# A change to a kernel

A Trainium2 kernel in raw Bass. Each change is traced through the code before it is run; then its result is given, and at the end why.

## The inputs

From the reference program:

~~~python
D_MODEL = 2048
BATCH = 1
SEQ = 256
DEPTH = 1
HEAD_DIM = 128
N_ATT_HEADS = 8
N_KV_GROUPS = 2
HEADS_PER_GROUP = N_ATT_HEADS // N_KV_GROUPS
ATT_WIDTH = N_ATT_HEADS * HEAD_DIM
KV_WIDTH = N_KV_GROUPS * HEAD_DIM
N_CONV_GROUPS = 8
CONV_WIDTH = N_CONV_GROUPS * HEAD_DIM
MIX_WIDTH = ATT_WIDTH + CONV_WIDTH
N_MIX_GROUPS = N_ATT_HEADS + N_CONV_GROUPS
N_BRANCH = 3
CMP_BLOCK = 32
CMP_STRIDE = 16
CMP_HIDDEN = 512
SLC_BLOCK = 64
N_SELECT = 16
WINDOW = 512
Q_BLOCK = 128
CONV_K = 3
PEER_HEADS = 8
N_KEYS = 128
N_EXPERTS = N_KEYS * N_KEYS
PEER_QDIM = 256
PEER_HALF = PEER_QDIM // 2
PEER_TOPK = 16
TOKEN_CHUNK = 128
ALPHA = (2.0 * DEPTH) ** 0.25
BETA = (8.0 * DEPTH) ** -0.25
LN_EPS = 1e-5
RMS_EPS = 1e-6
NEG_INF = -1e30
FORCE_BONUS = 1e4
SPLIT_SIZES = (ATT_WIDTH, KV_WIDTH, KV_WIDTH, KV_WIDTH, KV_WIDTH, KV_WIDTH, KV_WIDTH,
               N_ATT_HEADS * N_BRANCH, CONV_WIDTH, CONV_WIDTH, CONV_WIDTH)
IN_WIDTH = sum(SPLIT_SIZES)
def setup_inputs(seed: int = 0) -> dict:
    key = jax.random.key(seed)
    ks = jax.random.split(key, 24)
    L, D = DEPTH, D_MODEL
    nrm = lambda k, shape, sc: jax.random.normal(k, shape, jnp.float32) * sc
    col_scale = np.concatenate([
        np.ones(ATT_WIDTH), np.ones(KV_WIDTH), np.full(KV_WIDTH, BETA), np.ones(KV_WIDTH),
        np.full(KV_WIDTH, BETA), np.ones(KV_WIDTH), np.full(KV_WIDTH, BETA),
        np.ones(N_ATT_HEADS * N_BRANCH), np.full(CONV_WIDTH, BETA), np.ones(CONV_WIDTH),
        np.ones(CONV_WIDTH)]).astype(np.float32)
    return {
        'x': nrm(ks[0], (BATCH, SEQ, D), 1.0),
        'w_in': nrm(ks[1], (L, D, IN_WIDTH), D ** -0.5) * jnp.asarray(col_scale),
        'cmp_k_pos': nrm(ks[2], (L, CMP_BLOCK, HEAD_DIM), 0.1),
        'cmp_k_w1': nrm(ks[3], (L, CMP_BLOCK * HEAD_DIM, CMP_HIDDEN), (CMP_BLOCK * HEAD_DIM) ** -0.5),
        'cmp_k_b1': nrm(ks[4], (L, CMP_HIDDEN), 0.01),
        'cmp_k_w2': nrm(ks[5], (L, CMP_HIDDEN, HEAD_DIM), CMP_HIDDEN ** -0.5),
        'cmp_v_pos': nrm(ks[6], (L, CMP_BLOCK, HEAD_DIM), 0.1),
        'cmp_v_w1': nrm(ks[7], (L, CMP_BLOCK * HEAD_DIM, CMP_HIDDEN), (CMP_BLOCK * HEAD_DIM) ** -0.5),
        'cmp_v_b1': nrm(ks[8], (L, CMP_HIDDEN), 0.01),
        'cmp_v_w2': nrm(ks[9], (L, CMP_HIDDEN, HEAD_DIM), CMP_HIDDEN ** -0.5),
        'conv_w': nrm(ks[10], (L, CONV_K, CONV_WIDTH), 0.5),
        'head_norm_g': 1.0 + nrm(ks[11], (L, MIX_WIDTH), 0.02),
        'w_out': nrm(ks[12], (L, MIX_WIDTH, D), BETA * MIX_WIDTH ** -0.5),
        'ln1_g': 1.0 + nrm(ks[13], (L, D), 0.02),
        'ln1_b': nrm(ks[14], (L, D), 0.01),
        'w_query': nrm(ks[15], (L, D, PEER_HEADS * PEER_QDIM), D ** -0.5),
        'sub_keys': nrm(ks[16], (L, PEER_HEADS, 2, N_KEYS, PEER_HALF), PEER_HALF ** -0.5),
        'expert_u': nrm(ks[17], (L, N_EXPERTS, D), D ** -0.5),
        'expert_v': nrm(ks[18], (L, N_EXPERTS, D), BETA),
        'ln2_g': 1.0 + nrm(ks[19], (L, D), 0.02),
        'ln2_b': nrm(ks[20], (L, D), 0.01),
    }
def setup_inputs(seed=0):
    import zlib
    import numpy as np
    out = dict(_drawn_inputs(seed))
    spreads = {}
    factors = {'cmp_k_pos': 3.051, 'cmp_k_b1': 31.207, 'cmp_v_b1': 2.96, 'ln2_g': 8.508, 'ln2_b': 16.746}
    for name, (base, spread) in spreads.items():
        noise = np.random.default_rng([zlib.crc32(name.encode()), seed]).standard_normal(out[name].shape)
        drawn = base * np.exp(spread * noise) if base else spread * noise
        out[name] = __import__('jax').numpy.asarray(drawn.astype(out[name].dtype))
    for name, factor in factors.items():
        out[name] = (out[name] * factor).astype(out[name].dtype)
    return out
~~~

## The kernel

This version passes the check below. Parts that the changes do not touch are left out, as marked.

~~~python
import concourse.bass as bass
from concourse import mybir
F32 = mybir.dt.float32
F32R = mybir.dt.float32r
BF16 = mybir.dt.bfloat16
U32 = mybir.dt.uint32
ALU = mybir.AluOpType
ACT = mybir.ActivationFunctionType
AX = mybir.AxisListType
P = 128
D = 2048
SEQ = 256
KC = D // P
HD = 128
NH, NG = 8, 2
R = NH // NG
ATT_W = NH * HD
CONV_W = 1024
KV0 = ATT_W
GATE0 = KV0 + 6 * 256
U0 = GATE0 + 3 * NH
B0 = U0 + CONV_W
C0 = B0 + CONV_W
NCMP = (SEQ - 32) // 16 + 1
CHID = 512
NKEY = 128
TOPK = 16
NU = 16
RU = 8
RV = 7
AHEAD = 4
EARLY_V = 4
PH = 8
V0_PICKS = TOPK * PH
PE_PICKS = V0_PICKS + TOPK
RD = 6
FD = 40
FA = 24
ROWS = (NKEY - FD) * NKEY
LEAD = 3
G_TOK = 8
NG_T = P // G_TOK
PICKS = (P, P - TOPK)
IDS_AT = {(0, 4): 1, (8, 9): 10, (9, 1): 11, (9, 9): 12, (10, 1): 13, (10, 9): 14, (11, 1): 15}
IDS_AT.update({(n, 1): n + 1 for n in range(1, 9)})
HOT0_AT = {180 + 5 * b // 2: b for b in range(NG_T)}
HOT1_AT = {15 * TOPK + 4 + 4 * b // 3: b for b in range(9)}
HTW = SEQ + 2
TCOL = (slice(0, P), slice(P + 2, SEQ + 2))
JOBS = [(0, (0,)), (1, (0,)), (0, (1,)), (1, (1,))] + [(h, (0, 1)) for h in range(2, PH)]
QBANK = (4, 2)
SBANK = (7, 6)
ALPHA = 2.0 ** 0.25
SCALE = HD ** -0.5
LN_EPS = 1e-5
RMS_EPS = 1e-6
MASKED = 1e30
SLOPES = [2.0 ** (-8.0 * (h + 1) / NH) for h in range(NH)]
RING = 6
TILES = 22
KORD = [[0, 1, 2, 3, 8, 9, 10, 11, 4, 5, 6, 7, 12, 13, 14, 15]] + [list(range(KC))] * 3
def item_table():
    order = [("T", t, c) for t in range(2) for c in range(8)]
    for t in range(2, 10):
        for c in range(8):
            order += [("C", 8 * (t - 2) + c), ("T", t, c)]
    order += [("T", t, c) for t in range(10, TILES) for c in range(8)]
    order += [("O", j, i) for j in range(4) for i in range(KC)]
    return order
ORDER = item_table()
ITEM = {key: n for n, key in enumerate(ORDER)}
N_ITEMS = len(ORDER)
def T(t, c):
    return ITEM["T", t, c]
def C(q):
    return ITEM["C", q]
def O(j, i):
    return ITEM["O", j, i]
def done(t):
    return T(t, 7) + 1
def chunk_end(n):
    return T(n // 2, 4 * (n % 2) + 3) + 1 if n < 2 * TILES else O((n - 2 * TILES) // 4, 4 * (n % 4) + 3) + 1
def chunk_loads(n):
    return n // 4 + (n % 4 >= 2)
def kind_of(t):
    return ("c", "c", "K", "V", "Q", "Q", "C", "U", "B", "C", "U", "B", "K", "V", "Q", "Q", "C", "U", "B", "C", "U", "B")[t]
def evicted(t):
    act_tiles = [i for i in range(TILES) if kind_of(i) in "KVQC"]
    dve_tiles = [i for i in range(TILES) if kind_of(i) in "cUB"]
    return ("acc_act", act_tiles.index(t) + 1) if t in act_tiles else ("acc_dve", dve_tiles.index(t) + 1)
TAP_AT = {7: ((8, 2), (8, 3), (8, 4)), 10: ((12, 0), (12, 2), (12, 3)), 17: ((19, 0), (19, 2), (19, 3)),
          20: ((21, 5), (21, 6), (21, 7))}
def build(nc, x, w_in, cmp_k_pos, cmp_k_w1, cmp_k_b1, cmp_k_w2, cmp_v_pos, cmp_v_w1, cmp_v_b1, cmp_v_w2,
# ... lines 94 to 103 left out
    def at(name, shape, dt, offset=None):
        n = 2 if dt is BF16 else 4
        for s in shape[1:]:
            n *= s
        if offset is None:
            offset, top[0] = top[0], top[0] + (n + 31) // 32 * 32
        assert offset + n <= nc.sbuf_usable_end, name
        return nc.alloc_sbuf_tensor_at(name, shape, dt, offset=offset)
    K = 1024
# ... lines 113 to 127 left out
    def tmp(name, shape, dt=F32):
        n = 4
        for s in shape[1:]:
            n *= s
        t = at(name, shape, dt, pos[0])
        pos[0] += (n + 31) // 32 * 32
        assert pos[0] <= oc + 112 * K, name
        return t
# ... lines 136 to 186 left out
    wq_ring = [at(f"wq_ring{i}", [P, 4, 4, 512], F32, (oc + 64 * K, oc + 32 * K)[i]) for i in range(2)]
    scores = at("scores", [P, 16, 2, NKEY], F32, oc + 112 * K)
    rpos = [oc + 104 * K]
    def rtmp(name, shape, dt=F32):
        n = 4
        for s in shape[1:]:
            n *= s
        t = at(name, shape, dt, rpos[0])
        rpos[0] += (n + 31) // 32 * 32
        assert rpos[0] <= oc + 112 * K, name
        return t
    rs2 = rtmp("rs2", [P, 2, NKEY])
    t_val = rtmp("t_val", [P, 2, TOPK])
    t_idx = rtmp("t_idx", [P, 2, TOPK], U32)
# ... lines 201 to 206 left out
    eq = rtmp("eq", [P, 2, TOPK, 16])
    gb = rtmp("gb", [2, 2, 2 * NKEY])
    o_lo = top[0]
    w_lo = at("w_lo", [P, RING, 512], F32R)
    eid = at("eid", [P, NU, TOPK], U32, o_lo)
    b_val = at("b_val", [P, NU, TOPK], F32, o_lo + 1 * K)
    b_id = at("b_id", [P, 2, NU, TOPK], F32, o_lo + 2 * K)
    u_dot = at("u_dot", [P, NU, TOPK], F32, o_lo + 4 * K)
    gate = at("gate", [P, NU, TOPK], F32, o_lo + 5 * K)
# ... lines 216 to 254 left out
    psum_all = nc.alloc_psum_tensor("psum_all", [P, 8, 512], F32)
    bank = [psum_all[:, i, :] for i in range(8)]
# ... lines 257 to 266 left out
    S = {n: nc.alloc_semaphore(n) for n in names}
    s_w = [nc.alloc_semaphore(f"s_w{i}") for i in range(4)]
    s_x = [nc.alloc_semaphore(f"s_x{i}") for i in range(4)]
    s_wh = [nc.alloc_semaphore(f"s_wh{i}") for i in range(4)]
    s_w1 = [nc.alloc_semaphore(f"s_w1_{i}") for i in range(5)]
    s_wa = [nc.alloc_semaphore(f"s_wa{i}") for i in range(4)]
    s_wb = [nc.alloc_semaphore(f"s_wb{i}") for i in range(4)]
    s_u = [nc.alloc_semaphore(f"s_u{i}") for i in range(RU)]
    s_v = [nc.alloc_semaphore(f"s_v{i}") for i in range(RV)]
    s_d = [nc.alloc_semaphore(f"s_d{i}") for i in range(RD)]
    def bview(i, *shape):
        n = 1
        for s in shape:
            n *= s
        names_ = "abc"[:len(shape)]
        if len(shape) == 1:
            return bank[i][:, 0:n]
        return bank[i][:, 0:n].rearrange("p (%s) -> p %s" % (" ".join(names_), " ".join(names_)),
                                         **dict(zip(names_, shape)))
    def raw_item(n):
        key = ORDER[n]
        if key[0] == "C":
            return w1_ring[:, key[1] // 2 % 5, key[1] % 2, :]
        if key[0] == "O":
            return wo_ring[:, key[2] // 4, key[2] % 4, :]
        t, c = key[1:]
        return w_ring[:, (2 * t + c // 4) % 4, 2 * (c % 4):2 * (c % 4) + 2, :].rearrange("p k c -> p (k c)")
    def same_bank_before(n):
        before = [m for m in range(n) if JOBS[m][0] % 2 == JOBS[n][0] % 2]
        return before[-1] + 1 if before else 0
    def gb_count(n):
        return sum(1 for h, ts in JOBS[:n + 1] if 0 in ts)
    def query_done(n):
        h, ts = JOBS[n]
        if h % 2 and 1 in ts:
            return "wq_used", 2 * h + 2
        return "q_mm", sum(1 for g, us in JOBS[:n + 1] if not (g % 2 and 1 in us))
# ... lines 304 to 306 left out
    def _(sp):
        def load_x(q):
            sp.dma_start(xh[:, :, 512 * q:512 * q + 512], x_v[:, :, 512 * q:512 * q + 512]).then_inc(s_x[q], 16)
        def load_tile(n):
# ... lines 311 to 315 left out
            if kind in "KV":
                for b in range(2):
                    sp.dma_start(w_ring[:, n % 4, :, 128 * b:128 * b + 128], kv_v["KV".index(kind), g, b][:, rows, :]
                                 ).then_inc(s_w[n % 4], 16)
                return
            col = KV0 + 256 * t if t < 2 else (0, 0, 0, 256, C0, U0, B0, C0 + 256, U0 + 256, B0 + 256)[(t - 2) % 10] + 512 * g
            for m in range(2):
                sp.dma_start(w_ring[:, n % 4, 4 * m:4 * m + 4, :], win_v[:, 8 * hh + 4 * m:8 * hh + 4 * m + 4, col:col + 256]
# ... lines 324 to 331 left out
        def load_wq(j, q):
            for n in range(2):
                sp.dma_start(wq_ring[j % 2][:, q, 2 * n:2 * n + 2, :],
                             wq_v[:, 4 * q + 2 * n:4 * q + 2 * n + 2, 512 * j:512 * j + 512]
                             ).then_inc((s_wa, s_wb)[j % 2][q], 16)
# ... lines 337 to 354 left out
        for j in range(2, 4):
            for q in range(4):
                sp.wait_ge(S["wq_used"], 4 * (j - 2) + q + 1)
                load_wq(j, q)
        for f in range(FD):
            if f < RD:
                sp.wait_ge(S["dots_done"], TOPK * NU - RU + f + 1)
            else:
                sp.wait_ge(S["dense_used"], f - RD + 1)
            first = ROWS + NKEY * f
            sp.dma_start(u_slot[f % RD][:, :], expert_v[0][first:first + NKEY, :]).then_inc(s_d[f % RD], 16)
        for row, src in ((ln2g_sb, ln2_g), (ln2b_sb, ln2_b)):
            sp.dma_start(row[:, :], src.partition_broadcast(P).rearrange("p a d -> p (a d)")
# ... lines 368 to 375 left out
    def _(pool):
# ... lines 377 to 404 left out
        kw = dict(allow_small_or_imprecise_dtypes=True)
        nc.gpsimd.iota(iota_key[:, :], [[1, NKEY]], base=0, channel_multiplier=0, **kw)
        nc.gpsimd.iota(iota_row[:, :], [[1, FD]], base=NKEY - FD, channel_multiplier=0, **kw)
        nc.gpsimd.iota(dist1[:, :], [[-1, 256]], base=128, channel_multiplier=1, **kw)
        nc.gpsimd.iota(dist0[:, :], [[-1, 128]], base=0, channel_multiplier=1, **kw)
# ... lines 410 to 423 left out
        def load_w1(i):
            if i >= 5:
                pool.wait_ge(S["lo_done"], C(2 * (i - 5) + 1) + 1)
            pool.dma_start(w1_ring[:, i % 5, :, :], w1_v[i // 16][:, 2 * (i % 16):2 * (i % 16) + 2, :]
                           ).then_inc(s_w1[i % 5], 16)
# ... lines 429 to 443 left out
        def gather_u(n, k):
            m = TOPK * n + k
            if k == 0:
                pool.wait_ge(S["ids_ok"], n + 2 if n else 1)
            if m == 8:
                pool.wait_ge(S["ids_ok"], 2)
            if 2 <= m <= 6:
                pool.wait_ge(S["t1_mm"], min(m - 1, 4))
            if m >= RU:
                pool.wait_ge(S["dots_done"], m - RU + 1)
            nc.gpsimd.indirect_dma_start(out=u_slot[m % RU][:, :], out_offset=None, in_=expert_u[0],
                                         in_offset=bass.IndirectOffsetOnAxis(ap=eid[:, n, k:k + 1], axis=0)
                                         ).then_inc(s_u[m % RU], 16)
        def gather_v(n, k):
            m = TOPK * n + k
            if m == 0:
                pool.wait_ge(S["wq_used"], 12)
            if m == EARLY_V:
                pool.wait_ge(S["wq_used"], 16)
            if RV <= m < PE_PICKS + RV:
                pool.wait_ge(S["v_used"], m - RV + 1)
            if m >= PE_PICKS + RV:
                pool.wait_ge(S["v_dve"], m - RV - PE_PICKS + 1)
            src = bass.IndirectOffsetOnAxis(ap=eid[:, n, k:k + 1], axis=0)
            if n < NU - 1:
                nc.gpsimd.indirect_dma_start(out=v_slot[m % RV][:, :], out_offset=None, in_=expert_v[0], in_offset=src,
                                             bounds_check=ROWS - 1, oob_is_err=False).then_inc(s_v[m % RV], 16)
            else:
                nc.gpsimd.indirect_dma_start(out=v_slot[m % RV][:, :], out_offset=None, in_=expert_v[0], in_offset=src
                                             ).then_inc(s_v[m % RV], 16)
        for m in range(TOPK * AHEAD):
            gather_u(m // TOPK, m % TOPK)
            if m == TOPK * AHEAD - 9:
                for k in range(EARLY_V):
                    gather_v(0, k)
        sent = TOPK * AHEAD
        for m in range(EARLY_V, TOPK * NU):
            while sent < min(TOPK * NU, TOPK * AHEAD + (m + 1) * 5 // 4):
                gather_u(sent // TOPK, sent % TOPK)
                sent += 1
            if m == PE_PICKS:
                while sent < TOPK * NU:
                    gather_u(sent // TOPK, sent % TOPK)
                    sent += 1
            gather_v(m // TOPK, m % TOPK)
    @block.tensor
    def _(pe):
        def t_slot(t, c):
# ... lines 492 to 494 left out
            for kk in range(2):
                k = 2 * c + kk
                for b in range(2):
                    o = bank[t % 2][:, 256 * b:256 * b + 256]
                    half = slice(128 * b, 128 * b + 128)
                    if kind_of(t) != "V":
                        w = slice(256 * kk + 128 * b, 256 * kk + 128 * b + 128)
                        pairs = ((w_hi[:, r, w], act_hi[:, k, :]), (w_hi[:, r, w], act_lo[:, k, :]),
                                 (w_lo[:, r, w], act_hi[:, k, :]))
                    else:
                        w = slice(256 * kk, 256 * kk + 256)
                        pairs = ((act_hi[:, k, half], w_hi[:, r, w]), (act_hi[:, k, half], w_lo[:, r, w]),
# ... lines 507 to 511 left out
        def transpose_unit(u):
            if u % 2 == 0:
                pe.wait_ge(s_x[u // 2], 16)
            if u >= 4:
                pe.wait_ge(S["tr_lo"], u - 3)
            for kk in range(2):
                for t in range(2):
                    col = 128 * (2 * u + kk)
                    ins = nc.tensor.transpose(bank[4 + u % 4][:, 256 * kk + 128 * t:256 * kk + 128 * t + 128],
                                              xh[:, t, col:col + 128], ident[:, :])
            ins.then_inc(S["tr_done"], 1)
# ... lines 523 to 536 left out
        def hid_sum(kv):
            pe.wait_ge(S["hraw_ok"], kv + 1)
            nc.tensor.matmul(bank[(2, 4)[kv]][0:30, :], ident[0:62, 32:62], hraw[0:62, kv, :], start=False, stop=True,
                             skip_group_check=True).then_inc(S["hsum_mm"], 1)
        def hid_transposes():
            pe.wait_ge(S["hid_ready"], 2)
            for kv in range(2):
                for m in range(4):
                    o = bank[5][:, 128 * kv + 32 * m:128 * kv + 32 * m + 30]
                    ins = nc.tensor.transpose(o, hid[0:30, kv, 128 * m:128 * m + 128], ident[0:30, 0:30])
            ins.then_inc(S["hidT_mm"], 1)
        def compressed():
            pe.wait_ge(S["hidT_ok"], 1)
            pe.wait_ge(S["s_cw2"], 32)
            for m in range(4):
                nc.tensor.matmul(bank[6][:, 0:30], w2[:, 0, m, :], hidT[:, 0, m, 0:30], start=(m == 0), stop=(m == 3))
            for g in range(NG):
                for m in range(4):
                    ins = nc.tensor.matmul(bank[7][0:NCMP, 128 * g:128 * g + 128], hidT[:, 1, m, 15 * g:15 * g + 15],
                                           w2[:, 1, m, :], start=(m == 0), stop=(m == 3))
            ins.then_inc(S["cmp_mm"], 1)
        def gate_logits():
            pe.wait_ge(S["gw_ready"], 1)
            for k in range(KC):
                nc.tensor.matmul(bank[3][0:56, 0:SEQ], gw_hl[:, k, 0:56], act_hi[:, k, :], start=(k == 0), stop=False,
                                 skip_group_check=True)
                ins = nc.tensor.matmul(bank[3][0:24, 0:SEQ], gw_hl[:, k, 0:24], act_lo[:, k, :], start=False,
                                       stop=(k == KC - 1), skip_group_check=True)
            ins.then_inc(S["gate_mm"], 1)
        def gate_transposes():
            pe.wait_ge(S["graw_ok"], 1)
            for t in range(2):
                ins = nc.tensor.transpose(bank[7][:, 64 * t:64 * t + 56], g_raw[0:56, 128 * t:128 * t + 128], ident[0:56, 0:56])
            ins.then_inc(S["gateT_mm"], 1)
# ... lines 571 to 588 left out
        def transpose_probs(g, r):
            pe.wait_ge(S["probs_ready"], R * g + r + 1)
            for b in range(2):
                for c in range(2):
                    nc.tensor.transpose(bank[4][:, 256 * b + 128 * c:256 * b + 128 * c + 128],
                                        sc1[:, b, 128 * c:128 * c + 128], ident[:, :])
            for b in range(2):
                nc.tensor.transpose(bank[5][:, 128 * b:128 * b + 128], sc0[:, b, :], ident[:, :])
            for t in range(2):
                ins = nc.tensor.transpose(bank[5][0:16, 256 + 128 * t:384 + 128 * t], scc[:, t, :], ident[:, :])
            ins.then_inc(S["pt_done"], 1)
# ... lines 600 to 613 left out
        def mean_square(n, ready):
            pe.wait_ge(S["squared"], ready)
            nc.tensor.matmul(bank[2 + n][:, :], ones[:, :], sq[:, 2 * n:2 * n + 2, :].rearrange("p a t -> p (a t)"),
                             start=True, stop=True).then_inc(S["norm_mm"], 1)
        def out_item(j, i):
            n = O(j, i)
            k = KORD[j][i]
            acc = (6, 0)[j % 2]
            pe.wait_ge(S["lo_done"], n + 1)
            for b in range(2 if j < 3 else 1):
                half = slice(128 * b, 128 * b + 128)
                for m, (st, mv) in enumerate(((mix_hi, w_hi), (mix_hi, w_lo), (mix_lo, w_hi))):
                    ins = nc.tensor.matmul(bank[acc + b][:, :], st[:, k, half], mv[:, n % RING, :], start=(i == 0 and m == 0),
                                           stop=(i == KC - 1 and m == 2))
            ins.then_inc(S["slot_used"], 1)
        def t1_item(i):
            ins = nc.tensor.matmul(bank[1][:, :], mixr[:, i, :], wo_ring[:, i // 4, i % 4, :], start=(i == 0),
                                   stop=(i == KC - 1))
            if i % 4 == 3:
                ins.then_inc(S["t1_mm"], 1)
        def transpose_row(t, k0, k1, b):
            for k in range(k0, k1):
                ins = nc.tensor.transpose(bank[b][:, 128 * (k - k0):128 * (k - k0) + 128],
                                          xh[:, t, 128 * k:128 * k + 128], ident[:, :])
            ins.then_inc(S["yt_mm"], 1)
# ... lines 639 to 652 left out
        def scores_of(n):
            h, ts = JOBS[n]
            b = h % 2
            pe.wait_ge(S["qp_ok"], n + 1)
            if 0 in ts:
                for c in range(2):
                    ins = nc.tensor.matmul(bank[QBANK[b] + c][0:2, 384:512], qp[:, b, c, P:P + 2], skT[:, 2 * h + c, :],
                                           start=True, stop=True, skip_group_check=True)
                ins.then_inc(S["gb_mm"], 1)
            if same_bank_before(n):
                pe.wait_ge(S["score_ok"], same_bank_before(n))
            for t in ts:
                for c in range(2):
                    nc.tensor.matmul(bank[SBANK[b]][:, 256 * t + 128 * c:256 * t + 128 * c + 128], qp[:, b, c, TCOL[t]],
                                     skT[:, 2 * h + c, :], start=(t == ts[0] and c == 0), stop=False,
                                     skip_group_check=True)
            pe.wait_ge(S["gb_ok"], gb_count(n))
            pe.wait_ge(S["stT_ok"], 2 if 1 in ts else 1)
            for t in ts:
                ins = nc.tensor.matmul(bank[SBANK[b]][:, 256 * t:256 * t + 256], stT[0:2, t, :], gb[0:2, b, :],
                                       start=False, stop=True, skip_group_check=True)
            ins.then_inc(S["score_mm"], 1)
        pe.wait_ge(S["s_ident"], 1)
        units = (4, 4, 6, 6, 8, 8, 8, 8)
        for c in range(8):
            for u in range(units[c - 1] if c else 0, units[c]):
                transpose_unit(u)
            pe.wait_ge(S["tr_lo"], c + 1)
# ... lines 681 to 720 left out
        for j in range(4):
# ... lines 722 to 724 left out
            elif j == 1:
                for t in (20, 21):
                    pe.wait_ge(S[evicted(t)[0]], evicted(t)[1])
            else:
                pe.wait_ge(S["acc_dve"], 2 + 4 * NG + j - 1)
            if j == 1:
# ... lines 731 to 775 left out
        def transpose_stats(t, b):
            pe.wait_ge(S["std_ok"], t + 1)
            pe.wait_ge(S["mean_ok"], t + 1)
            nc.tensor.transpose(bank[b][0:2, 0:P], st2[:, t, :], ident[:, :]).then_inc(S["st_mm"], 1)
# ... lines 780 to 789 left out
        transpose_row(1, 4, 8, 1)
        pe.wait_ge(S["hT_act"], 2)
        transpose_row(1, 8, 12, 0)
        pe.wait_ge(S["hT_act"], 3)
        transpose_row(1, 12, 16, 1)
        pe.wait_ge(S["hT_act"], 4)
        transpose_stats(1, 0)
        pe.wait_ge(S["hT_act"], 5)
        for n in range(2, len(JOBS)):
            pe.wait_ge(S["qp_ok"], same_bank_before(n))
            pe.wait_ge(S["gb_ok"], gb_count(same_bank_before(n) - 1))
            for c in range(2):
                for k in range(KC):
                    query_mm(n, c, k)
                if c == 0 and n > 2:
                    scores_of(n - 1)
        scores_of(len(JOBS) - 1)
        def pick_transposes(t):
            pe.wait_ge(S["coef_ok"], (PH, NU - 1)[t])
            n = PICKS[t]
            units = slice(PH * t, PH * t + n // TOPK)
            for i, src in enumerate((b_id[:, 0, units, :], b_id[:, 1, units, :], b_val[:, units, :])):
                ins = nc.tensor.transpose(bank[(2, 6)[t]][0:n, P * i:P * i + P], src.rearrange("p n k -> p (n k)"), ident[:, :])
            ins.then_inc(S["pick_mm"], 1)
        def dense_rows(t, b):
            g, n = NG_T * t + b, PICKS[t]
            pe.wait_ge(S["hot_ok"], g + 1)
            if g >= 2:
                pe.wait_ge(S["dense_ok"], g - 1)
            for i in range(G_TOK):
                ins = nc.tensor.matmul(bank[4 * t + g % 2][:, FD * i:FD * i + FD], hot2[0:n, g % 2, i, :], hot1[0:n, g % 2, i, :],
                                       start=True, stop=True, skip_group_check=True)
            ins.then_inc(S["dense_mm"], 1)
        def dense_mm(t, f):
            src = dense0[:, f, :] if t == 0 else dense1[f >= FA][:, f - FA * (f >= FA), :]
            for q in range(4):
                ins = nc.tensor.matmul(bank[(4 if t == 0 else 0) + q][:, :], src, u_slot[f % RD][:, 512 * q:512 * q + 512],
                                       start=False, stop=(f == FD - 1))
                if f == FD - 1:
                    ins.then_inc(S[("t0_sum", "t1_sum")[t]], 1)
            if t and f < FD - RD:
                ins.then_inc(S["dense_used"], 1)
        for m in range(PE_PICKS):
            n, k = divmod(m, TOPK)
            if k == 0:
                pe.wait_ge(S["diag_ok"], n + 1)
            if m == 80:
                pick_transposes(0)
            if m % 2 and 93 <= m < 93 + 2 * NG_T:
                dense_rows(0, (m - 93) // 2)
            if m == V0_PICKS:
                for q in range(4):
                    ins = nc.tensor.matmul(bank[4 + q][:, :], ident_a[:, :], xh[:, 0, 512 * q:512 * q + 512],
                                           start=False, stop=True)
                ins.then_inc(S["t0_part"], 1)
                pe.wait_ge(S["dense_ok"], NG_T)
            pe.wait_ge(s_v[m % RV], 16 * (m // RV + 1))
            for q in range(4):
                ins = nc.tensor.matmul(bank[(4 if n < PH else 0) + q][:, :], diag[:, n % 2, k, :],
                                       v_slot[m % RV][:, 512 * q:512 * q + 512], start=(m in (0, V0_PICKS)), stop=False)
            ins.then_inc(S["v_used"], 1)
        pe.wait_ge(S["part_ok"], 1)
        pick_transposes(1)
        for b in range(NG_T):
            dense_rows(1, b)
        pe.wait_ge(S["dense_ok"], 2 * NG_T)
        for q in range(4):
            nc.tensor.matmul(bank[4 + q][:, :], ident[:, :], sum0[:, 512 * q:512 * q + 512], start=True, stop=False)
        for f in range(FD + LEAD):
            if f < FD:
                pe.wait_ge(s_d[f % RD], 16 * (f // RD + 1))
                dense_mm(0, f)
            if f >= LEAD:
                dense_mm(1, f - LEAD)
    @block.scalar
    def _(act):
        at_item = [0]
        def hi_to(end):
            while at_item[0] < end:
                n = at_item[0]
                key = ORDER[n]
                if key[0] == "C":
# ... lines 872 to 876 left out
                elif key[2] % 4 == 0:
                    m = 2 * key[1] + key[2] // 4 if key[0] == "T" else 2 * TILES + 4 * key[1] + key[2] // 4
                    act.wait_ge(s_w[m % 4], 32 * chunk_loads(m))
                if n >= RING:
# ... lines 881 to 883 left out
        def transpose_hi(u):
            act.wait_ge(S["tr_done"], u + 1)
            nc.scalar.activation(act_hi[:, 2 * u:2 * u + 2, :], bview(4 + u % 4, 2, SEQ), ACT.Copy
                                 ).then_inc(S["tr_hi"], 1)
        def tile_out(t, dst, src, scale=1.0):
            act.wait_ge(S["slot_used"], done(t))
            nc.scalar.activation(dst, src, ACT.Copy, scale=scale).then_inc(S["acc_act"], 1)
# ... lines 891 to 903 left out
        def block_hi(kv):
            act.wait_ge(S["blk_raw"], kv + 1)
            nc.scalar.activation(blk_hl[:, kv, :, 0:30], blk[:, :, :], ACT.Copy).then_inc(S["blk_hi_ok"], 1)
        def hidden_raw(kv):
            act.wait_ge(S["hid_mm"], kv + 1)
            nc.scalar.activation(hraw[0:62, kv, :], bank[(2, 4)[kv]][0:62, :], ACT.Copy).then_inc(S["hraw_ok"], 1)
        def hidden(kv):
            act.wait_ge(S["hsum_mm"], kv + 1)
            nc.scalar.activation(hid[0:30, kv, :], bank[(2, 4)[kv]][0:30, :], ACT.Gelu_apprx_tanh
                                 ).then_inc(S["hid_ready"], 1)
# ... lines 914 to 928 left out
        def probs_out(g, r):
            act.wait_ge(S["pt_done"], R * g + r + 1)
            nc.scalar.activation(pT1[:, :, :, :].rearrange("p b c t -> p (b c t)"), bank[4][:, :], ACT.Copy
                                 ).then_inc(S["pt_act"], 1)
        def att_out(g, r):
            act.wait_ge(S["o_done"], R * g + r + 1)
            if g and r == 0:
                act.wait_ge(S["mix_ready"], 1)
            nc.scalar.activation(y_sb[:, r, :], bank[6][:, 0:SEQ], ACT.Copy).then_inc(S["y_att"], 1)
        def square(n, convs):
            if convs:
                act.wait_ge(S["y_conv"], convs)
            else:
                act.drain()
            nc.scalar.activation(sq[:, 2 * n:2 * n + 2, :], y_sb[:, 2 * n:2 * n + 2, :], ACT.Square
                                 ).then_inc(S["squared"], 1)
        def log_rms(n, count):
            act.wait_ge(S["norm_mm"], count)
            nc.scalar.activation(sq[:, 2 * n:2 * n + 2, :], bview(2 + n, 2, SEQ), ACT.Ln, bias=eps[:, 0:1])
        def inverse_rms(n):
            nc.scalar.activation(sq[:, 2 * n:2 * n + 2, :], sq[:, 2 * n:2 * n + 2, :], ACT.Exp, scale=-0.5
                                 ).then_inc(S["rms_ok"], 1)
        def table_of(func):
            act.drain()
            nc.scalar.activation(warm[:, :], eps[:, 0:1], func)
        def mix_att(g):
            act.wait_ge(S["mixf_ready"], (1, 2)[g])
            nc.scalar.activation(mix_hi[:, R * g:R * g + R, :], y_sb[:, 0:4, :], ACT.Copy).then_inc(S["mix_hi_ok"], 1)
        def mix_conv(g, b0, b1, count):
            act.wait_ge(S["mixf_ready"], count)
            nc.scalar.activation(mix_hi[:, NH + R * g + b0:NH + R * g + b1, :], y_sb[:, 4 + b0:4 + b1, :], ACT.Copy
                                 ).then_inc(S["mix_hi_ok"], 1)
# ... lines 961 to 971 left out
        for t in range(2, TILES):
            for c in range(8):
                hi_to(T(t, c))
                if c == (2 if t < 10 else 5) and kind_of(t - 1) in "KVQC":
                    evict(t - 1)
                if (t, c) == (3, 7):
# ... lines 978 to 1065 left out
        def row_out(t, k0, k1, b, ready):
            act.wait_ge(S["yt_mm"], ready)
            for k in range(k0, k1):
                ins = nc.scalar.activation(hT[:, k, TCOL[t]], bank[b][:, 128 * (k - k0):128 * (k - k0) + 128], ACT.Copy,
                                           scale=lncol[:, k:k + 1])
            ins.then_inc(S["hT_act"], 1)
        def root_of(t):
            act.wait_ge(S["var_ok"], t + 1)
            nc.scalar.activation(st2[:, t, 1:2], lnmv[:, t, 1:2], ACT.Sqrt, bias=eps[:, 1:2]).then_inc(S["std_ok"], 1)
        def stats_out(t, b):
            act.wait_ge(S["st_mm"], t + 1)
            nc.scalar.activation(stT[0:2, t, :], bank[b][0:2, 0:P], ACT.Copy).then_inc(S["stT_ok"], 1)
        def query_out(n):
            h, ts = JOBS[n]
            b = h % 2
            cols = slice(0 if 0 in ts else P + 2, SEQ + 2 if 1 in ts else P + 2)
            sem, count = query_done(n)
            act.wait_ge(S[sem], count)
            nc.scalar.activation(qp[:, b, :, cols], psum_all[:, QBANK[b]:QBANK[b] + 2, cols], ACT.Copy
                                 ).then_inc(S["qp_ok"], 1)
        def gb_out(n):
            b = JOBS[n][0] % 2
            act.wait_ge(S["gb_mm"], gb_count(n))
            nc.scalar.activation(gb[0:2, b, :].rearrange("p (c n) -> p c n", c=2),
                                 psum_all[0:2, QBANK[b]:QBANK[b] + 2, 384:512], ACT.Copy).then_inc(S["gb_ok"], 1)
        def score_out(n):
            h, ts = JOBS[n]
            act.wait_ge(S["score_mm"], n + 1)
            if h == 3:
                act.wait_ge(S["h1_ok"], 1)
            nc.scalar.activation(scores[:, 2 * h + ts[0]:2 * h + ts[-1] + 1, :, :],
                                 bview(SBANK[h % 2], 2, 2, NKEY)[:, ts[0]:ts[-1] + 1, :, :], ACT.Copy
                                 ).then_inc(S["score_ok"], 1)
        row_out(0, 12, 14, 3, 4)
# ... lines 1100 to 1103 left out
        score_out(0)
        def expo_gate(n):
            act.wait_ge(S["ids_ok"], n + 2)
            nc.scalar.activation(b_val[:, n, :], b_val[:, n, :], ACT.Exp, bias=n_max[:, n:n + 1],
                                 scale=lnrs[:, n // PH:n // PH + 1], accum_out=g_sum[:, n:n + 1]).then_inc(S["exp_ok"], 1)
        def gelu_unit(n):
            act.wait_ge(S["dots_done"], TOPK * (n + 1))
            nc.scalar.activation(u_dot[:, n, :], u_dot[:, n, :], ACT.Gelu_apprx_tanh).then_inc(S["gelu_ok"], 1)
        def diagonals(n):
            act.wait_ge(S["coef_ok"], n + 1)
            if n >= 2:
                act.wait_ge(S["v_used"], TOPK * (n - 1))
            for k in range(TOPK):
                ins = nc.scalar.activation(diag[:, n % 2, k, :], ident[:, :], ACT.Copy, scale=gate[:, n, k:k + 1])
            ins.then_inc(S["diag_ok"], 1)
        def root(t):
            act.wait_ge(S["var2_ok"], t + 1)
            nc.scalar.activation(l2rs[:, t:t + 1], l2mv[:, t, 1:2], ACT.Sqrt, bias=eps2[:, 0:1]
                                 ).then_inc(S["std2_ok"], 1)
# ... lines 1123 to 1129 left out
        for n in range(2, len(JOBS)):
# ... lines 1131 to 1134 left out
            if n in (5, 7, 8):
                expo_gate((5, 7, 8).index(n))
                gelu_unit((5, 7, 8).index(n))
        def picks_out(t):
            act.wait_ge(S["pick_mm"], t + 1)
            n = PICKS[t]
            nc.scalar.activation(pickT[0:n, t, :, :].rearrange("p a t -> p (a t)"), bank[(2, 6)[t]][0:n, 0:3 * P], ACT.Copy
                                 ).then_inc(S["pick_ok"], 1)
        def dense_out(t, b):
            g = NG_T * t + b
            act.wait_ge(S["dense_mm"], g + 1)
            cols = slice(G_TOK * b, G_TOK * b + G_TOK)
            src = bview(4 * t + g % 2, G_TOK, FD)
            if t == 0:
                nc.scalar.activation(dense0[:, :, cols].rearrange("p f t -> p t f"), src, ACT.Copy
                                     ).then_inc(S["dense_ok"], 1)
            else:
                nc.scalar.activation(dense1[0][:, :, cols].rearrange("p f t -> p t f"), src[:, :, 0:FA], ACT.Copy)
                nc.scalar.activation(dense1[1][:, :, cols].rearrange("p f t -> p t f"), src[:, :, FA:FD], ACT.Copy
                                     ).then_inc(S["dense_ok"], 1)
        def unit(n):
            expo_gate(n)
            gelu_unit(n)
        act.wait_ge(S["eps2_ok"], 1)
        unit(3)
        diagonals(0)
        diagonals(1)
        unit(4)
        diagonals(2)
        unit(5)
        diagonals(3)
        unit(6)
        unit(7)
        diagonals(4)
        unit(8)
        diagonals(5)
        unit(9)
        diagonals(6)
        picks_out(0)
        unit(10)
        for b in range(NG_T):
            if b == 2:
                diagonals(7)
            if b in (5, 11):
                unit(11 + b // 11)
            if b == 11:
                diagonals(8)
            dense_out(0, b)
        act.wait_ge(S["t0_part"], 1)
        for q in range(4):
            ins = nc.scalar.activation(sum0[:, 512 * q:512 * q + 512], bank[4 + q][:, :], ACT.Copy)
        ins.then_inc(S["part_ok"], 1)
        unit(13)
        unit(14)
        expo_gate(15)
        picks_out(1)
        for b in range(NG_T):
            if b == 10:
                gelu_unit(15)
            dense_out(1, b)
        for t in range(2):
            root(t)
    @block.vector
    def _(dve):
        V = nc.vector
        at_item = [0]
        def lo_to(end):
            while at_item[0] < end:
                n = at_item[0]
                dve.wait_ge(S["hi_done"], n + 1)
                V.tensor_tensor(w_lo[:, n % RING, :], raw_item(n), w_hi[:, n % RING, :].bitcast(F32), ALU.subtract
                                ).then_inc(S["lo_done"], 1)
                at_item[0] += 1
        def transpose_lo(u):
            dve.wait_ge(S["tr_hi"], u + 1)
            V.tensor_tensor(act_lo[:, 2 * u:2 * u + 2, :], bview(4 + u % 4, 2, SEQ),
                            act_hi[:, 2 * u:2 * u + 2, :].bitcast(F32), ALU.subtract).then_inc(S["tr_lo"], 1)
        def blocks(kv):
            dve.wait_ge(S["slot_used"], done(kv))
            for g in range(NG):
                for hh in range(2):
                    src = bank[kv][:, 256 * g + 16 * hh:256 * g + 16 * hh + 240].rearrange("p (n s) -> p s n", s=16)
                    add = params[:, 40 + 32 * kv + 16 * hh:56 + 32 * kv + 16 * hh].unsqueeze(2).to_broadcast([P, 16, NCMP])
                    V.tensor_tensor(blk[:, 16 * hh:16 * hh + 16, 15 * g:15 * g + 15], src, add, ALU.add)
            dve.drain().then_inc(S["blk_raw"], 1)
            dve.drain().then_inc(S["acc_dve"], 1)
        def blocks_lo(kv):
            dve.wait_ge(S["blk_hi_ok"], kv + 1)
            V.tensor_tensor(blk_hl[:, kv, :, 32:62], blk[:, :, :], blk_hl[:, kv, :, 0:30].bitcast(F32), ALU.subtract
                            ).then_inc(S["blk_ready"], 1)
            dve.drain()
# ... lines 1226 to 1253 left out
        def probs_out(g, r):
            dve.wait_ge(S["pt_done"], R * g + r + 1)
            V.tensor_copy(pT0[:, :, :], bview(5, 2, 128))
            V.tensor_copy(pTc[0:16, :, :], bank[5][0:16, 256:512].rearrange("p (t n) -> p t n", t=2)
                          ).then_inc(S["pt_dve"], 1)
        def conv_in(t):
            dve.wait_ge(S["slot_used"], done(t))
            dve.wait_ge(S["acc_act"], evicted(t - 1)[1])
            V.tensor_tensor(cu[:, :, 2:SEQ + 2], bview(t % 2, 2, SEQ), c_sb[:, :, :], ALU.mult
                            ).then_inc(S["acc_dve"], 1)
            dve.drain()
        def conv_tap(t, tap):
            g, pair = (t - 2) // 10, (t - 2) % 10 // 8
            for b in range(2):
                w = params[:, 8 * tap + R * g + 2 * pair + b:8 * tap + R * g + 2 * pair + b + 1]
                if tap == 0:
                    V.tensor_scalar(cv[:, b, :], cu[:, b, 0:SEQ], w, None, ALU.mult)
                else:
                    V.scalar_tensor_tensor(cv[:, b, :], cu[:, b, tap:tap + SEQ], w, cv[:, b, :], ALU.mult, ALU.add)
            dve.drain()
        def conv_out(t):
            pair = (t - 2) % 10 // 9
            dve.wait_ge(S["slot_used"], done(t))
            V.tensor_tensor(y_sb[:, 4 + 2 * pair:6 + 2 * pair, :], bview(t % 2, 2, SEQ), cv[:, :, :], ALU.mult)
            dve.drain().then_inc(S["acc_dve"], 1)
            dve.drain().then_inc(S["y_conv"], 1)
        def normed(g, n, count):
            dve.wait_ge(S["rms_ok"], count)
            for b in range(2 * n, 2 * n + 2):
                col = 24 + NH * (b // 4) + R * g + b % 4
                V.scalar_tensor_tensor(y_sb[:, b, :], y_sb[:, b, :], params[:, col:col + 1], sq[:, b, :],
                                       ALU.mult, ALU.mult)
        def lo_att(g, count):
            dve.wait_ge(S["mix_hi_ok"], count)
            V.tensor_tensor(mix_lo[:, R * g:R * g + R, :], y_sb[:, 0:4, :], mix_hi[:, R * g:R * g + R, :].bitcast(F32),
                            ALU.subtract)
        def lo_conv(g, b0, b1, count):
            dve.wait_ge(S["mix_hi_ok"], count)
            c = NH + R * g
            V.tensor_tensor(mix_lo[:, c + b0:c + b1, :], y_sb[:, 4 + b0:4 + b1, :], mix_hi[:, c + b0:c + b1, :].bitcast(F32),
                            ALU.subtract)
        def out_rows(j):
            acc = (6, 0)[j % 2]
            dve.wait_ge(S["slot_used"], O(j, KC - 1) + 1)
            for b in range(2):
                cols = xh[:, b, 512 * j:512 * j + 512]
                ins = V.scalar_tensor_tensor(cols, cols, ALPHA, bank[acc + b][:, :], ALU.mult, ALU.add)
            ins.then_inc(S["acc_dve"], 1)
            dve.drain()
            for b in range(2):
                V.bn_stats(lnst[:, b, j, :], xh[:, b, 512 * j:512 * j + 512])
# ... lines 1305 to 1323 left out
        for t in range(2, TILES):
            for c in range(8):
                lo_to(T(t, c))
                first = 2 if t < 10 else 5
                if t > 2 and c == first and kind_of(t - 1) == "U":
                    conv_in(t - 1)
# ... lines 1330 to 1398 left out
        def row_t0(j):
            dve.wait_ge(S["yt_mm"], j + 1)
            V.tensor_tensor(hT[:, 4 * j:4 * j + 4, TCOL[0]], bview((2, 3, 2)[j], 4, P),
                            lncol[:, 4 * j:4 * j + 4].unsqueeze(2).to_broadcast([P, 4, P]), ALU.mult
                            ).then_inc(S["hT_dve"], 1)
        def mix_raw(k0, k1):
            V.tensor_tensor(mixr[:, k0:k1, :], mix_hi[:, k0:k1, P:SEQ].bitcast(F32), mix_lo[:, k0:k1, P:SEQ].bitcast(F32),
                            ALU.add)
# ... lines 1407 to 1425 left out
        def last_row(t):
            cols = xh[:, t, 1536:2048]
            V.scalar_tensor_tensor(cols, cols, ALPHA, bank[t][:, :], ALU.mult, ALU.add).then_inc(S["row3_ok"], 1)
            dve.drain()
            V.bn_stats(lnst[:, t, 3, :], cols)
        def mean_of(t):
            dve.drain()
            V.bn_aggr(lnmv[:, t, :], lnst[:, t, :, :])
            dve.drain().then_inc(S["var_ok"], 1)
            V.tensor_scalar(st2[:, t, 0:1], lnmv[:, t, 0:1], -1.0, None, ALU.mult).then_inc(S["mean_ok"], 1)
        def inverse_std(t):
            dve.wait_ge(S["std_ok"], t + 1)
            V.reciprocal(lnrs[:, t:t + 1], st2[:, t, 1:2])
            dve.drain()
        def token_major(t, half):
            if half == 0:
                V.scalar_tensor_tensor(xh[:, t, :], xh[:, t, :], lnmv[:, t, 0:1], ln_g[:, :], ALU.subtract, ALU.mult)
            else:
                V.scalar_tensor_tensor(xh[:, t, :], xh[:, t, :], lnrs[:, t:t + 1], ln_b[:, :], ALU.mult, ALU.add)
            dve.drain()
# ... lines 1446 to 1454 left out
        def first_ids():
# ... lines 1456 to 1486 left out
            for a in range(2):
                V.tensor_reduce(b_id[:, a, 0, 0:8], eq[:, a, 0:8, 0:8], AX.X, ALU.add)
            dve.drain()
            V.scalar_tensor_tensor(eid[:, 0, 0:8], b_id[:, 0, 0, 0:8], float(NKEY), b_id[:, 1, 0, 0:8], ALU.mult, ALU.add
                                   ).then_inc(S["ids_ok"], 1)
        def ids(n):
            t, h = divmod(n, PH)
            if 1 <= n < PH:
                dve.wait_ge(S["score_ok"], h + 1 if h < 2 else h + 3)
            src = scores[:, 2 * h + t, :, :]
            for a in range(2):
# ... lines 1498 to 1536 left out
            dve.drain()
            V.tensor_reduce(b_id[:, :, n, :], eq[:, :, :, :], AX.X, ALU.add)
            dve.drain()
            new = slice(0 if n else 8, TOPK)
            V.scalar_tensor_tensor(eid[:, n, new], b_id[:, 0, n, new], float(NKEY), b_id[:, 1, n, new], ALU.mult, ALU.add
                                   ).then_inc(S["ids_ok"], 1)
        def dot(n, k):
            m = TOPK * n + k
            dve.wait_ge(s_u[m % RU], 16 * (m // RU + 1))
            V.scalar_tensor_tensor(u_slot[m % RU][:, :], u_slot[m % RU][:, :], 1.0, xh[:, n // PH, :], ALU.mult, ALU.mult,
                                   accum_out=u_dot[:, n, k:k + 1]).then_inc(S["dots_done"], 1)
        def gates_of(n):
            dve.wait_ge(S["exp_ok"], n + 1)
            V.reciprocal(g_inv[:, n:n + 1], g_sum[:, n:n + 1])
            dve.wait_ge(S["gelu_ok"], n + 1)
            dve.drain()
            V.scalar_tensor_tensor(b_val[:, n, :], u_dot[:, n, :], g_inv[:, n:n + 1], b_val[:, n, :], ALU.mult, ALU.mult)
            dve.drain()
            V.scalar_tensor_tensor(gate[:, n, :], b_id[:, 0, n, :], float(NKEY - FD) if n < NU - 1 else float(NKEY),
                                   b_val[:, n, :], ALU.is_lt, ALU.mult).then_inc(S["coef_ok"], 1)
        def hot_rows(t, b):
            g, n = NG_T * t + b, PICKS[t]
            cols = slice(G_TOK * b, G_TOK * b + G_TOK)
            if b == 0:
                dve.wait_ge(S["pick_ok"], t + 1)
            if g >= 2:
                dve.wait_ge(S["dense_mm"], g - 1)
            row, key, coef = (pickT[0:n, t, i, cols].unsqueeze(2) for i in range(3))
            V.tensor_tensor(hot1[0:n, g % 2, :, :], iota_row[0:n, :].unsqueeze(1).to_broadcast([n, G_TOK, FD]),
                            row.to_broadcast([n, G_TOK, FD]), ALU.is_equal)
            V.tensor_tensor(hot2[0:n, g % 2, :, :], iota_key[0:n, :].unsqueeze(1).to_broadcast([n, G_TOK, NKEY]),
                            key.to_broadcast([n, G_TOK, NKEY]), ALU.is_equal)
            dve.drain()
            V.tensor_tensor(hot1[0:n, g % 2, :, :], hot1[0:n, g % 2, :, :], coef.to_broadcast([n, G_TOK, FD]), ALU.mult
                            ).then_inc(S["hot_ok"], 1)
        def add_row(m):
            n, k = divmod(m, TOPK)
            dve.wait_ge(s_v[m % RV], 16 * (m // RV + 1))
            V.scalar_tensor_tensor(xh[:, 1, :], v_slot[m % RV][:, :], gate[:, n, k:k + 1], xh[:, 1, :], ALU.mult, ALU.add)
            dve.drain().then_inc(S["v_dve"], 1)
        def stats_of(t):
            dve.drain()
            V.bn_aggr(l2mv[:, t, :], l2st[:, t, :, :])
            dve.drain().then_inc(S["var2_ok"], 1)
        def root_inverse(t):
            dve.wait_ge(S["std2_ok"], t + 1)
            V.reciprocal(l2rs[:, t:t + 1], l2rs[:, t:t + 1])
            dve.drain()
        V.memset(eps2[:, :], LN_EPS).then_inc(S["eps2_ok"], 1)
        first_ids()
        dve.wait_ge(S["s_lnb"], 16)
        token_major(0, 1)
        ids(0)
        for n in range(NU):
            for k in range(TOPK):
                dot(n, k)
                if (n, k) == (0, 1):
                    dve.wait_ge(S["t1_mm"], 4)
                    last_row(1)
                    mean_of(1)
                if (n, k) in IDS_AT:
                    ids(IDS_AT[n, k])
                if (n, k) == (0, 8):
                    inverse_std(1)
                    dve.wait_ge(S["yt_mm"], 9)
                    for half in range(2):
                        token_major(1, half)
                    dve.drain().then_inc(S["h1_ok"], 1)
                if n and k == (10 if n < NU - 1 else 2):
                    gates_of(n - 1)
                m = TOPK * n + k
                if m in HOT0_AT:
                    hot_rows(0, HOT0_AT[m])
                if m in HOT1_AT:
                    hot_rows(1, HOT1_AT[m])
        for b in range(len(HOT1_AT), NG_T):
            hot_rows(1, b)
        V.tensor_scalar(xh[:, 1, :], xh[:, 1, :], ALPHA, None, ALU.mult)
        dve.drain()
        for m in range(PE_PICKS, TOPK * NU):
            if m == PE_PICKS + TOPK:
                gates_of(NU - 1)
            if m == TOPK * NU - 10:
                for q in range(4):
                    dve.wait_ge(S["t0_sum"], q + 1)
                    V.bn_stats(l2st[:, 0, q, :], bank[4 + q][:, :])
                stats_of(0)
            if m == TOPK * NU - 8:
                dve.wait_ge(S["s_ln2row"], 32)
                root_inverse(0)
# ... lines 1627 to 1629 left out
                V.scalar_tensor_tensor(y0[:, :], y0[:, :], l2rs[:, 0:1], ln2b_sb[:, :], ALU.mult, ALU.add
                                       ).then_inc(S["final_ok"], 1)
            if m == TOPK * NU - 3:
                dve.wait_ge(S["t1_sum"], 4)
                V.tensor_tensor(xh[:, 1, :], xh[:, 1, :], psum_all[:, 0:4, :].rearrange("p a b -> p (a b)"), ALU.add)
# ... lines 1635 to 1647 left out
_INS = ['x', 'w_in', 'cmp_k_pos', 'cmp_k_w1', 'cmp_k_b1', 'cmp_k_w2', 'cmp_v_pos', 'cmp_v_w1', 'cmp_v_b1',
        'cmp_v_w2', 'conv_w', 'head_norm_g', 'w_out', 'ln1_g', 'ln1_b', 'w_query', 'sub_keys', 'expert_u',
        'expert_v', 'ln2_g', 'ln2_b']
def kernel(**inputs):
# ... lines 1652 to 1657 left out
    for name in _INS:
        a = _np.ascontiguousarray(inputs[name])
        arrays[f"in_{name}_dram"] = a
        args.append(nc.dram_tensor(f"in_{name}_dram", a.shape, _mybir.dt.from_np(a.dtype), kind="ExternalInput").ap())
    out = nc.dram_tensor("out_0_dram", (1, SEQ, D), _mybir.dt.float32, kind="ExternalOutput").ap()
# ... lines 1663 to 1666 left out
~~~

## The check

Each version is built for the chip and then run in the instruction-level simulator with its race detector on. The run must end, and the outputs must be finite and agree with the reference within bounds. A version can fail by a data race, a semaphore race, a deadlock, NaN or inf, wrong values, a read of memory that it has not written, or a refusal by the build. The simulator fills memory that was never written with NaN and refuses most reads of bytes that still belong to an earlier tile.

## Change 1, to the kernel above

~~~diff
--- before.py
+++ after.py
@@ -40,11 +40,11 @@
 LEAD = 3
 G_TOK = 8
 NG_T = P // G_TOK
-PICKS = (P, P - TOPK)
+PICKS = (P, P - 2 * TOPK)
 IDS_AT = {(0, 4): 1, (8, 9): 10, (9, 1): 11, (9, 9): 12, (10, 1): 13, (10, 9): 14, (11, 1): 15}
 IDS_AT.update({(n, 1): n + 1 for n in range(1, 9)})
 HOT0_AT = {180 + 5 * b // 2: b for b in range(NG_T)}
-HOT1_AT = {15 * TOPK + 4 + 4 * b // 3: b for b in range(9)}
+HOT1_AT = {14 * TOPK + 5 + 7 * b // 4: b for b in range(NG_T)}
 HTW = SEQ + 2
 TCOL = (slice(0, P), slice(P + 2, SEQ + 2))
 JOBS = [(0, (0,)), (1, (0,)), (0, (1,)), (1, (1,))] + [(h, (0, 1)) for h in range(2, PH)]
@@ -465,7 +465,7 @@
             if m >= PE_PICKS + RV:
                 pool.wait_ge(S["v_dve"], m - RV - PE_PICKS + 1)
             src = bass.IndirectOffsetOnAxis(ap=eid[:, n, k:k + 1], axis=0)
-            if n < NU - 1:
+            if n < NU - 2:
                 nc.gpsimd.indirect_dma_start(out=v_slot[m % RV][:, :], out_offset=None, in_=expert_v[0], in_offset=src,
                                              bounds_check=ROWS - 1, oob_is_err=False).then_inc(s_v[m % RV], 16)
             else:
@@ -805,7 +805,7 @@
                     scores_of(n - 1)
         scores_of(len(JOBS) - 1)
         def pick_transposes(t):
-            pe.wait_ge(S["coef_ok"], (PH, NU - 1)[t])
+            pe.wait_ge(S["coef_ok"], (PH, NU - 2)[t])
             n = PICKS[t]
             units = slice(PH * t, PH * t + n // TOPK)
             for i, src in enumerate((b_id[:, 0, units, :], b_id[:, 1, units, :], b_val[:, units, :])):
@@ -843,14 +843,17 @@
                                            start=False, stop=True)
                 ins.then_inc(S["t0_part"], 1)
                 pe.wait_ge(S["dense_ok"], NG_T)
+            if m == V0_PICKS + 4:
+                pe.wait_ge(S["part_ok"], 1)
+                pick_transposes(1)
+            if m > V0_PICKS + 4 and m % 4 != 3:
+                dense_rows(1, (m - V0_PICKS - 5) * 3 // 4)
             pe.wait_ge(s_v[m % RV], 16 * (m // RV + 1))
             for q in range(4):
                 ins = nc.tensor.matmul(bank[(4 if n < PH else 0) + q][:, :], diag[:, n % 2, k, :],
                                        v_slot[m % RV][:, 512 * q:512 * q + 512], start=(m in (0, V0_PICKS)), stop=False)
             ins.then_inc(S["v_used"], 1)
-        pe.wait_ge(S["part_ok"], 1)
-        pick_transposes(1)
-        for b in range(NG_T):
+        for b in range(8, NG_T):
             dense_rows(1, b)
         pe.wait_ge(S["dense_ok"], 2 * NG_T)
         for q in range(4):
@@ -1185,13 +1188,14 @@
             ins = nc.scalar.activation(sum0[:, 512 * q:512 * q + 512], bank[4 + q][:, :], ACT.Copy)
         ins.then_inc(S["part_ok"], 1)
         unit(13)
-        unit(14)
+        expo_gate(14)
         expo_gate(15)
         picks_out(1)
         for b in range(NG_T):
-            if b == 10:
-                gelu_unit(15)
+            if b == 7:
+                gelu_unit(14)
             dense_out(1, b)
+        gelu_unit(15)
         for t in range(2):
             root(t)
     @block.vector
@@ -1552,7 +1556,7 @@
             dve.drain()
             V.scalar_tensor_tensor(b_val[:, n, :], u_dot[:, n, :], g_inv[:, n:n + 1], b_val[:, n, :], ALU.mult, ALU.mult)
             dve.drain()
-            V.scalar_tensor_tensor(gate[:, n, :], b_id[:, 0, n, :], float(NKEY - FD) if n < NU - 1 else float(NKEY),
+            V.scalar_tensor_tensor(gate[:, n, :], b_id[:, 0, n, :], float(NKEY - FD) if n < NU - 2 else float(NKEY),
                                    b_val[:, n, :], ALU.is_lt, ALU.mult).then_inc(S["coef_ok"], 1)
         def hot_rows(t, b):
             g, n = NG_T * t + b, PICKS[t]
@@ -1602,7 +1606,7 @@
                     for half in range(2):
                         token_major(1, half)
                     dve.drain().then_inc(S["h1_ok"], 1)
-                if n and k == (10 if n < NU - 1 else 2):
+                if n and k == (10 if n < NU - 2 else 2):
                     gates_of(n - 1)
                 m = TOPK * n + k
                 if m in HOT0_AT:
~~~

### Trace

**Step 1: the hunks.**
- `PICKS` becomes (128, 96). This sets the partition count of `pickT`, `hot1` and `hot2` for t=1.
- `HOT1_AT` starts at dot 229 and covers all 16 groups.
- `gather_v`: unit 14 loses the bounds check (`v_slot`, `s_v`).
- `pick_transposes(1)` waits for `coef_ok` 14 and writes bank 6.
- PE loop: `part_ok` and `pick_transposes(1)` move to m=132. `dense_rows(1, ...)` is called inside the loop (banks 4 and 5, `hot_ok`, `dense_ok`, `dense_mm`), and the tail loop covers b=8..15.
- ACT: `gelu_unit(14)` moves to before `dense_out(1,7)`, and `gelu_unit(15)` moves after the loop.
- `gates_of`: unit 14 keeps every row. Gates 13 and 14 are both computed at k=2.

**Step 2: do units and ranges agree?** `units = slice(PH * t, PH * t + n // TOPK)` gives 8..13, with 96 rows. Unit 14 now multiplies by `is_lt` 128, so all its picks stay in `gate`. Its gathers are unbounded and it takes no part in the dense path. Each pick of units 8..13 is split at row 88 between the two paths. The three places agree.

**Step 3: the wait at PE m=132.** `coef_ok` 14 needs `gates_of(13)`, which runs at n=14, k=2 (dot 226).
- With PE held at 132, `v_used` is 132. Pool passes `gather_v` up to m=138, because that needs m-6 ≤ 132.
- Before `gather_v(138)` the target is 64 + 139*5//4 = 237, so the load for dot 226 is already issued.
- `unit(13)` sits after `part_ok` on ACT and needs 224 dots.
- `part_ok` needs `t0_part`, which PE gives at m=128.

Nothing here waits on PE passing 132, so this place does not hang. Bank 6 was read by ACT into `sum0` before `part_ok`, so the transposes into it are ordered.

**Step 4: DVE groups.** The keys of `HOT1_AT` are 229 + 7b//4. b=0 gives 229, b=1 gives 230, b=2 gives 232, b=8 gives 243 and b=15 gives 255. They are distinct and all lie inside the dot loop, so the tail `range(16, 16)` is empty. `hot_rows(1,0)` waits for `pick_ok` 2. ACT gives it after `expo_gate(15)`, whose wait is `ids_ok` 17. `first_ids` and `ids(0..15)` give 17 increments, the last at (11,1).

**Step 5: which groups does PE run in the loop?** The line is `if m > V0_PICKS + 4 and m % 4 != 3: dense_rows(1, (m - V0_PICKS - 5) * 3 // 4)`. The product is formed before the floor division:

| m | m-133 | b |
|---|---|---|
| 133 | 0 | 0 |
| 134 | 1 | 3//4 = 0 |
| 135 | | skipped |
| 136 | 3 | 9//4 = 2 |
| 137 | 4 | 3 |
| 138 | 5 | 15//4 = 3 |
| 139 | | skipped |
| 140 | 7 | 5 |
| 141 | 8 | 6 |
| 142 | 9 | 27//4 = 6 |
| 143 | | skipped |

There are eight calls, and the groups are 0, 0, 2, 3, 3, 5, 6, 6. Groups 1, 4 and 7 are never run, since the tail starts at 8.

**Step 6: are the repeated calls ordered against ACT?** Both calls with b=0 have g=16. Each waits for `hot_ok` 17 and `dense_ok` 15, and each writes `bank[4 * t + g % 2]`, which is bank 4. The first raises `dense_mm` to 17. That releases `dense_out(1,0)` on ACT (`act.wait_ge(S["dense_mm"], g + 1)`), which reads bank 4 and then raises `dense_ok` to 17.

The second call, at m=134, asks only for `dense_ok` 15, met before the read. Between the two calls PE waits on `s_v[133 % RV]`, set by a gather of a V row. That gather depends on `v_used`, and the u loads beside it on `dots_done`, not on this ACT read. `diag_ok` 9 was waited for at m=128. No chain orders ACT's read of bank 4 before PE's second write. The Trainium skill's PSUM page says two engines on one bank and quadrant at once raise a collision, and that the hardware does not arbitrate. The two accesses are unordered on every schedule.

**Step 7: the hot buffers.** `hot_rows(1,2)` has g=18, rewrites slot 0 and waits for `dense_mm` 17. The first b=0 call meets that count, while the second b=0 call still has to read `hot2[0:n, 0]` and `hot1[0:n, 0]`. PE's later reads and DVE's writes have no edge between them. This is a second race, of SBUF kind. The pairs at b=3 and b=6 repeat both patterns.

**Step 8: the values.** `dense_out(1,1)` waits for `dense_mm` 18, met by the second b=0 call. It then reads bank 5, which received nothing for group 1 and still holds sums of token half 0. Tokens 8..15 of `dense1` would get finite but wrong coefficients, and so would groups 4 and 7. This would surface as wrong outputs later than the races.

**Step 9: could a hang come sooner?** Eight calls plus eight in the tail bring `dense_mm` to 32, so the totals match.
- DVE b=4 (dot 236) needs 19, the call at m=136, whose `hot_ok` 19 comes from b=2.
- b=7 (dot 241) needs 22, the call at m=140, with `hot_ok` 22 from b=5 and `dense_ok` 20 from ACT's b=3.
- `gates_of(14)` at dot 242 needs `gelu_ok` 15. ACT reaches it after `dense_out(1,6)`, needing `dense_mm` 23 from m=141, which asks for `hot_ok` 23, given at dot 239.
- Pool before `gather_v(140)` has sent u up to 239, needing 232 dots, already past.
- b=9 (dot 244) needs 24, from m=142, before Pool's bulk send at v pick 144 matters.
- `gelu_unit(14)` waits for 240 dots, and DVE passes dot 239 needing only `dense_mm` 21.

No cycle appears.

**Step 10: unseen places.** The allocation lines for `dense1`, `hot1`, `hot2` and `pickT` are left out, so whether earlier use overlaps other live buffers cannot be judged.

**Step 11: forecast.** The index formula repeats groups 0, 3 and 6. PE's second write of bank 4 is unordered with ACT's read, and DVE's rewrite of the hot slot is unordered with PE's second read. Both precede any output comparison and hold on every schedule. Wrong values rank after them, and no hang is expected. The race detector should report a data race first.

Verdict before the run: it fails with a data race (chance of passing: 2 in 100).

### Result

The version failed with a data race.

~~~text
PsumBankConflict: PSUM bank conflict (core 0): PE WRITE(psum_all) and the earlier Activation READ(psum_all) both use PSUM bank 4, partitions 0-31, and nothing orders them: the earlier instruction is Activation instruction #682 and engine PE is only synchronized with Activation instructions through #680.
Prior Instruction I-9241 : ACT Activation out=[dt.float32@dense1b_141_set:[[2048, 128], [1, 8], [128, 16]]] in=[dt.float32@psum_all_set+2072:[[4096, 128], [40, 8], [1, 16]], 0, 1, 0] func=ActivationFunctionType.Copy  update:S[dense_ok]++1
Current Instruction I-7412 :  PE Matmult wait:S[dense_ok]>=15 out=[dt.float32@psum_all_set+2048:[[4096, 128], [1, 40]]] in=[dt.float32@hot1_137_set:[[640, 96], [1, 40]], dt.float32@hot2_138_set:[[2048, 96], [1, 128]]] start_tensor_calc=True stop_tensor_calc=True tile_size=(128, 128) tile_position=(0, 0) 
~~~

## Trying a fix

Steps 5 and 6 found this: PE instruction I-7412, waiting only for `dense_ok` 15, is the repeated group 0 write of bank 4. The earlier read is Activation #682 from `dense_out(1, 0)`. PE is synchronized only through #680. Numbering calls 0 to 7 once cures steps 7 and 8 too.

~~~diff
--- before.py
+++ after.py
@@ -848,5 +848,5 @@
                 pick_transposes(1)
             if m > V0_PICKS + 4 and m % 4 != 3:
-                dense_rows(1, (m - V0_PICKS - 5) * 3 // 4)
+                dense_rows(1, ((m - V0_PICKS - 5) * 3 + 1) // 4)
             pe.wait_ge(s_v[m % RV], 16 * (m // RV + 1))
             for q in range(4):
~~~

Offsets 0, 1, 3, 4, 5, 7, 8, 9 now give groups 0 to 7, and the tail gives 8 to 15. Each bank rewrite waits for its reader and each hot slot rewrite for its matmuls. The counts close without a cycle: group 7 at m=142 needs `hot_ok` 24, from dot 241, and `dense_ok` 22. The remaining risk is that `dense1`, now written during the pick loop, shares bytes with a buffer placed in left-out lines. Chance of passing: 82 in 100.

The patched version passed the check.

The run confirms that the forecast held: with groups 0 to 7 called once each, the version passes in the simulator; it was not run on a chip. The patch cures the fault and adds no wait, and it gives up no part of the change: the eight calls stay at the same values of `m`. The forecast's worry about where `dense1` lies rested on left-out lines, and the pass shows no fault there.

## Why change 1 failed

The deciding rule, from the message and the Trainium skill's PSUM page, is that two engines on one bank and quadrant must be ordered. Before the change, `for b in range(NG_T)` visited each group once and in order, so waiting for `g - 1` protected each bank reuse. A chip would be harmed too: the page describes a collision error and wrong reads if the accesses overlap, and the skipped groups give wrong coefficients in any case (chip effect not run).

The trace in hindsight. The forecast was right. Steps 5 and 6 decided it, with the pair, bank and wait that the message names. The hot slot race of step 7 and the wrong groups of step 8 were not reported by the failing run, which stopped at the conflict. The patched version has neither, since each group is called once. Step 9 found no cycle. That stays not run for the failing version, while the patched version, with calls at the same eight `m` values, completed. Step 10 left the unprinted allocations open; the pass of the patched version shows no fault there in the simulator.

To carry over. When a producer loop is interleaved into another loop by an index formula, list the index for every trip and check that each group appears exactly once and in order, because waits such as `g - 1` and counts such as `g + 1` rely on it.
